# A change to a kernel

A Trainium2 kernel in raw Bass. Each change is traced through the code before it is run; then its result is given, and at the end why.

## The inputs

From the reference program:

~~~python
D_MODEL = 1024
BATCH = 1
SEQ = 256
DEPTH = 1
N_META = 16
SSD_EXPAND = 2
D_INNER = SSD_EXPAND * D_MODEL
SSD_HEADDIM = 64
SSD_HEADS = D_INNER // SSD_HEADDIM
SSD_GROUPS = 4
SSD_HPG = SSD_HEADS // SSD_GROUPS
D_STATE = 128
CONV_K = 4
CONV_DIM = D_INNER + 2 * SSD_GROUPS * D_STATE
CHUNK = 256
DT_MIN = 1e-3
DT_MAX = 1e-1
MLA_HEADS = 16
QK_NOPE = 64
QK_ROPE = 32
V_HEAD = 64
Q_LORA = 384
KV_LORA = 256
ROPE_THETA = 10000.0
Q_BLOCK = 128
N_EXPERTS = 32
TOP_K = 4
D_EXPERT = D_MODEL
SWIGLU_ALPHA = 1.702
SWIGLU_LIMIT = 7.0
MOE_BLOCK = 256
EPS = 1e-5
MLA_EPS = 1e-6
IN_SPLITS = [
    D_INNER,
    D_INNER + CONV_DIM,
    D_INNER + CONV_DIM + SSD_HEADS,
    D_INNER + CONV_DIM + SSD_HEADS + Q_LORA,
    D_INNER + CONV_DIM + SSD_HEADS + Q_LORA + KV_LORA + QK_ROPE,
]
IN_COLS = IN_SPLITS[-1] + 2 * D_MODEL
kernel_name = "meta_ssd_mla_gated_moe_block"
~~~

The reference program's inputs, by name, type and shape:

~~~text
x: float32 [1, 256, 1024]
meta_tokens: float32 [16, 1024]
norm_mix: float32 [1, 1024]
w_in: float32 [1, 1024, 7872]
conv_w: float32 [1, 4, 3072]
conv_b: float32 [1, 3072]
dt_bias: float32 [1, 32]
a_log: float32 [1, 32]
d_skip: float32 [1, 32]
ssd_norm: float32 [1, 2048]
w_ssd_out: float32 [1, 2048, 1024]
q_norm: float32 [1, 384]
w_uq: float32 [1, 384, 1536]
kv_norm: float32 [1, 256]
w_ukv: float32 [1, 256, 2048]
w_o: float32 [1, 1024, 1024]
w_out: float32 [1, 1024, 1024]
norm_ffn: float32 [1, 1024]
w_router: float32 [1, 1024, 32]
b_router: float32 [1, 32]
w_mlp1: float32 [1, 32, 1024, 2048]
b_mlp1: float32 [1, 32, 2048]
w_mlp2: float32 [1, 32, 1024, 1024]
b_mlp2: float32 [1, 32, 1024]
norm_final: float32 [1024]
~~~

## The kernel

This version passes the check below. Parts that the changes do not touch are left out, as marked.

~~~python
import concourse.bass as bass
from concourse import mybir
from contextlib import ExitStack
F32 = mybir.dt.float32
F32R = mybir.dt.float32r
I32 = mybir.dt.int32
U32 = mybir.dt.uint32
ALU = mybir.AluOpType
ACT = mybir.ActivationFunctionType
AX = mybir.AxisListType
P = 128
D = 1024
KD = D // P
NMETA, SEQ = 16, 256
NB = 3
L = NMETA + SEQ
# ... lines 17 to 24 left out
NOPE, ROPE, VH = 64, 32, 64
# ... lines 26 to 28 left out
E = 32
# ... lines 30 to 47 left out
SLOT_OF = {"dkv": 0, "qa": 1, "B": 2, "C": 0, "uq0": 1, "uq1": 2, "ukv": 0, "xs0": 1, "xs1": 2, "xs2": 1, "xs3": 2, "z0": 1}
# ... lines 49 to 52 left out
NSLOT, SLOT = 6, 4096
PIECE = KD * P
NSPLIT = 3
UNIT = 4096
W1_UNITS, W2_UNITS = 4, 2
E_UNITS = W1_UNITS + W2_UNITS
# ... lines 59 to 61 left out
EXTRA_AT = [0, 11264]
# ... lines 63 to 71 left out
def meta_ssd_mla_moe(nc, x, meta, slabs, vecs, rows, wts, b1, b2, out):
    ctx = ExitStack()
    with ctx:
# ... lines 75 to 78 left out
        with ExitStack() as lent:
            for name, at, n in [("hn_lo", 3 * SLOT, KD * L), ("AT_hi", 3 * SLOT + 3072, SEQ),
# ... lines 81 to 84 left out
                if at > end:
                    lent.enter_context(nc.sbuf_tensor(f"before_{name}", [P, at - end], F32))
                overlays[name] = lent.enter_context(nc.sbuf_tensor(name, [P, n], F32R))
                end = at + n
# ... lines 89 to 103 left out
        def w(at, n):
            return work[:, at:at + n]
        def sm(at, n):
            return small[:, at:at + n]
        def v(name, i=0, n=None):
            a, b = VEC[name]
            return vec[:, a + i:(b if n is None else a + i + n)]
# ... lines 111 to 124 left out
        PAIR = 2 * QH
# ... lines 126 to 172 left out
        actT = w(4096, 512).rearrange("p (j t) -> p j t", j=4)
# ... lines 174 to 179 left out
        actT_last = xgT
# ... lines 181 to 218 left out
        w1_in = [sem(f"w1_in{i}") for i in range(W1_UNITS)]
        w1_odd_in = [sem(f"w1_odd_in{i}") for i in range(W1_UNITS)]
        w2_in = [sem(f"w2_in{i}") for i in range(W2_UNITS)]
        extra_in = [sem(f"extra_in{i}") for i in range(len(EXTRA_AT))]
        up_used, down_used = sem("up_used"), sem("down_used")
# ... lines 224 to 257 left out
        down_done, ob_ready, scattered = sem("down_done"), sem("ob_ready"), sem("scattered")
# ... lines 259 to 265 left out
        def slab(name):
            at = SLOT_OF[name] * SLOT
            return ring[:, at:at + SLABS[SLAB[name]][1]]
# ... lines 269 to 285 left out
        w1_sb = [ring[:, s * SLOT:s * SLOT + UNIT] for s in W1_SLOT]
        w1_odd = [w(at, UNIT) for at in ODD_AT]
        w2_sb = [ring[:, s * SLOT:s * SLOT + UNIT] for s in W2_SLOT]
        extra = [w(at, UNIT // 2) for at in EXTRA_AT]
# ... lines 290 to 298 left out
        def _(sp):
# ... lines 300 to 302 left out
            sp.dma_start(xtok[:, 1, :], x[P - NMETA:2 * P - NMETA, :]).then_inc(x_in[1], 16)
            sp.dma_start(xtok[0:TAIL, 2, :], x[2 * P - NMETA:SEQ, :]).then_inc(x_in[2], 16)
            def unit_of(e, u):
                return wts[bass.ds((e * E_UNITS + u) * P, P), :]
            def load_w1(e, u, odd):
                buf, arrival = (w1_odd, w1_odd_in) if odd else (w1_sb, w1_in)
                sp.dma_start(buf[u], unit_of(e, u)).then_inc(arrival[u], 16)
            def load_w2(e, c):
                sp.dma_start(w2_sb[c], unit_of(e, W1_UNITS + c)).then_inc(w2_in[c], 16)
            def load_extra(i):
                half = unit_of(1, W1_UNITS)[:, i * (UNIT // 2):(i + 1) * (UNIT // 2)]
                sp.dma_start(extra[i], half).then_inc(extra_in[i], 16)
            for i, (name, n) in enumerate(SLABS):
                s = SLOT_OF[name]
                turn = NEIGHBOURS[s].index(name)
                if turn:
                    sp.wait_ge(*used[NEIGHBOURS[s][turn - 1]])
                sp.dma_start(slab(name), slabs[:, OFF[i]:OFF[i] + n]).then_inc(slab_in[s], 16)
                if name == "g0":
                    load_w1(1, 0, True)
                elif name == "so2":
                    sp.wait_ge(proj_done, len(UNITS))
                    for i in range(2):
                        sp.dma_start(b1all[i * E:(i + 1) * E, :].rearrange("e (j c) -> e j c", j=2),
                                     b1.rearrange("e (j i c) -> e j i c", j=2, i=2)[:, :, i, :]).then_inc(bias_in, 16)
                    for n in range(2):
                        sp.dma_start(b2all[SLOTS + n * E:SLOTS + (n + 1) * E, :], b2[:, n * 512:(n + 1) * 512]).then_inc(bias_in, 16)
                    load_w1(0, 0, False)
                    load_extra(0)
                elif name == "so3":
                    sp.wait_ge(yn_ready, NX)
                    sp.dma_start(xres[:, 0, :], x[0:P, :]).then_inc(xres_in, 16)
                    sp.dma_start(xres[:, 1, :], x[P:2 * P, :]).then_inc(xres_in, 16)
                    for n in range(2):
                        sp.dma_start(nfin[n], rows[:, D + n * 512:D + (n + 1) * 512]).then_inc(rows_in, 16)
            TURN = 11
            def load_up(e, t, odd):
                for u in range(W1_UNITS):
                    if u < W1_UNITS - 1:
                        sp.wait_ge(up_used, (t - 2) * (W1_UNITS - 1) + u + 1)
                    else:
                        sp.wait_ge(up_done, t - 1)
                    load_w1(e, u, odd)
            def load_down(e, t):
                sp.wait_ge(down_used, t)
                load_w2(e, 0)
                sp.wait_ge(down_done, t)
                load_w2(e, 1)
            sp.wait_ge(*used["so3"])
            load_w1(0, 3, False)
            sp.wait_ge(out_done, 2 * KD)
            load_w1(0, 1, False)
            load_w1(0, 2, False)
            sp.wait_ge(merged, 2 * KD)
            sp.dma_start(nf, rows[:, 0:D]).then_inc(rows_in, 16)
            load_w1(1, 1, True)
            load_w1(1, 2, True)
            load_extra(1)
            sp.wait_ge(*used["wout0"])
            load_w2(0, 0)
            sp.wait_ge(*used["wout1"])
            load_w2(0, 1)
            sp.wait_ge(xn_ready, 4)
            sp.wait_ge(h1_squared, 4)
            sp.wait_ge(h1_kept, 1)
            load_w1(1, 3, True)
            load_up(2, 2, 0)
            load_up(3, 3, 1)
            sp.wait_ge(down_done, 1)
            load_w2(1, 1)
            load_w2(2, 0)
            load_up(4, 4, 0)
            sp.wait_ge(down_done, 2)
            load_w2(2, 1)
            with sp.Fori(1, TURN) as i:
                for odd in (0, 1):
                    e = 2 * i + odd
                    load_up(e + 3, e + 3, 1 - odd)
                    load_down(e + 1, e + 1)
            for e in range(2 * TURN, E - 3):
# ... lines 383 to 392 stand in the diff
                    load_down(0, r * E)
                    with sp.Fori(0, E // 2 - 1) as i:
                        for odd in (0, 1):
                            e = 2 * i + odd
                            load_up(e + 2, r * E + e + 2, odd)
                            load_down(e + 1, r * E + e + 1)
                    load_down(E - 1, r * E + E - 1)
            for n in range(2):
                sp.wait_ge(y0_ready, n + 1)
                sp.dma_start(out[0:P, n * 512:(n + 1) * 512], fin[:, 0, n * 512:(n + 1) * 512]).then_inc(y_out, 16)
            sp.wait_ge(y_out, 64)
        @block.gpsimd
        def _(pool):
            steps = 0
            def link(ins):
                nonlocal steps
                steps += 1
                ins.then_inc(pool_step, 1)
                pool.wait_ge(pool_step, steps)
            link(pool.memset(shifted[:, :], 0.0))
            pool.affine_select(out=shifted[:, :], in_=shifted[:, :], pattern=[[-1, 2 * P]], compare_op=ALU.not_equal, fill=1.0,
                               base=P - NMETA, channel_multiplier=1).then_inc(consts_ready, 1)
            pool.memset(sm(0, 16), 0.0)
            pool.memset(As[:, :], 0.0)
            pool.memset(mid[:, 2, :], 0.0).then_inc(meta_zero, 1)
            pool.memset(xraw[:, :, 0:3], 0.0).then_inc(zeros_ready, 1)
            pool.wait_ge(consts_ready, 1)
            pool.tensor_tensor(ident2[:, :], ident[:, 0:E + 1], ident[:, E:2 * E + 1], ALU.add)
            link(pool.memset(ones[:, :], 1.0))
            link(pool.memset(tri[:, :], 1.0))
            link(pool.affine_select(out=tri[:, 0:P], in_=tri[:, 0:P], pattern=[[1, P]], compare_op=ALU.is_ge, fill=0.0,
                                    base=0, channel_multiplier=-1))
            link(pool.memset(keymask[:, :], 0.0))
            link(pool.affine_select(out=keymask[:, L - P:L], in_=keymask[:, L - P:L], pattern=[[-1, P]],
                                    compare_op=ALU.is_ge, fill=NEG, base=0, channel_multiplier=1))
            link(pool.iota(iota_slot[:, :], pattern=[[1, SLOTS]], base=0, channel_multiplier=0,
                           allow_small_or_imprecise_dtypes=True))
            pool.iota(iota_e[:, :], pattern=[[1, E]], base=0, channel_multiplier=0,
                      allow_small_or_imprecise_dtypes=True).then_inc(consts_ready, 1)
            for c in range(NX):
                pool.wait_ge(proj_read, U["z", c] + 1)
                link(pool.tensor_scalar(ztanh[:, c % 2, :], ztanh[:, c % 2, :], 1.0, None, ALU.add))
                if c:
                    pool.wait_ge(y2_ready, c)
                pool.tensor_tensor(zw, ztanh[:, c % 2, :], zcopy[:, c % 2, :], ALU.mult).then_inc(zw_ready, 1)
            pool.wait_ge(diff_ready, NX)
            pool.wait_ge(diff2_ready, NX)
            pool.memset(PW[:, :, :], -1.0).then_inc(moe_zero, 1)
            for c in range(NX):
                pool.wait_ge(y2_hi_ready, c + 1)
                pool.tensor_tensor(y2_lo[:, c, :], y2T[:, c, :], y2_hi[c], ALU.subtract).then_inc(y2_lo_ready, 1)
            pool.wait_ge(merged, 2 * KD)
            pool.memset(wpad[:, :, :], 0.0).then_inc(moe_zero, 1)
            pool.wait_ge(rows_in, 48)
            for b in range(2):
                for n in range(2):
                    half = slice(n * 512, (n + 1) * 512)
                    pool.wait_ge(h1_ready, 2 * b + n + 1)
                    pool.tensor_tensor(xn[:, b, half], h1[:, b, half], nf[:, half], ALU.mult).then_inc(xn_ready, 1)
                pool.wait_ge(xn_ready, 2 * b + 2)
                pool.wait_ge(rsn_ready, b + 1)
                pool.tensor_scalar(xn[:, b, :], xn[:, b, :], rsh[:, b:b + 1], None, ALU.mult).then_inc(xn_scaled, 1)
        @block.scalar
        def _(a):
            a.wait_ge(meta_zero, 1)
            for b in ORDER:
                n = BLOCKS[b][1]
                a.wait_ge(x_in[b], 16 if b else 32)
                a.activation(junk[0:n, b, :], xtok[0:n, b, :], ACT.Square, accum_out=ssx[0:n, b:b + 1]).then_inc(x_squared, 1)
            def unit(kind, i):
                u = U[kind, i]
                a.wait_ge(proj_done, u + 1)
                return bank[u % 2]
            def hn_hi_of(i):
                a.wait_ge(hnN_ready, i + 1)
                a.activation(hn_hi[:, 4 * i:4 * i + 4, :], hnN[:, 4 * i:4 * i + 4, :], ACT.Copy).then_inc(hn_hi_ready, 1)
            def hi_of(p):
                a.wait_ge(*arrived(PIECES[p][0]))
                if p >= NSPLIT:
                    a.wait_ge(*PIECES[p - NSPLIT][2])
# ... lines 473 to 573 left out
            def diff2_of(c):
# ... lines 575 to 577 left out
                for b, (lo, at) in enumerate(DECAY_AT):
                    col = b * HEADS_S + 2 * c + 1
                    last = a.activation(decay[:, c % 2, 1, at:at + SEQ - lo], bank[4][:, lo:SEQ], ACT.Relu,
# ... lines 581 to 655 left out
            def expert_round(r):
# ... lines 657 to 660 left out
                def actT_of(t, actT=actT):
                    a.wait_ge(act_trans, t + 1)
                    a.activation(actT[:, :, :].rearrange("p j t -> p (j t)"), bank[7][:, :], ACT.Copy,
                                 scale=0.5).then_inc(actT_ready, 1)
                def ob_of(t, at=6):
                    a.wait_ge(down_done, t + 1)
                    a.activation(ob[:, :], bank[at][:, :], ACT.Copy).then_inc(ob_ready, 1)
                def step(t, gathers, routing):
# ... lines 669 to 676 left out
                    if not gathers:
                        actT_of(t + 1, actT_last)
# ... lines 679 to 684 left out
                step(t0, True, r is FIRST)
# ... lines 686 to 688 left out
                if r is FIRST:
                    cm.append(a.value_load(cmax_i[0:1, 0:1], min_val=0, max_val=SEQ))
                ob_of(t0 + E - 1, 4)
            FIRST = 0
            cm = []
            a.wait_ge(count_ready, 1)
            expert_round(FIRST)
# ... lines 696 to 713 left out
        def _(d):
# ... lines 715 to 728 left out
            def rsqrt(y, val, tmp, done=None):
# ... lines 730 to 735 left out
                if done is None:
# ... lines 737 to 797 left out
            for at in (KVL + ROPE, KVL + 2 * ROPE):
                d.tensor_tensor(ckk[:, :, at:at + 16], kr[:, 0], kr[:, 1], ALU.subtract)
                d.tensor_tensor(ckk[:, :, at + 16:at + ROPE], kr[:, 2], kr[:, 3], ALU.add)
# ... lines 801 to 817 left out
            def silu_of(c):
                d.wait_ge(conv_tanh, c + 1)
                at = slice(NMETA, L) if 4 <= c < 8 else slice(0, L)
                dst = BT[:, c, :] if c < 4 else CT[:, c - 4, :] if c < 8 else xT[:, c - 8, :]
                d.scalar_tensor_tensor(dst, convt[:, c % 2, at], 1.0, conv[:, c % 3, at], ALU.add,
# ... lines 823 to 884 left out
            for at in (E, 3 * E):
                last = d.tensor_tensor(AT_hi[at:at + E, :], AT[at:at + E, :], AT_hi[at:at + E, :], ALU.subtract)
# ... lines 887 to 928 left out
            def diff_of(c):
# ... lines 930 to 932 left out
                for b, (lo, at) in enumerate(DECAY_AT):
                    col = b * HEADS_S + 2 * c
                    last = d.tensor_scalar(decay[:, c % 2, 0, at:at + SEQ - lo], bank[2][:, lo:SEQ], As[:, col:col + 1],
# ... lines 936 to 986 left out
            for u in range(PSO - PG):
# ... lines 988 to 991 left out
                chunks = [] if g is None else range(CHUNKS_PER_GROUP * g, CHUNKS_PER_GROUP * (g + 1))
                if stage is not None:
# ... lines 994 to 998 left out
                elif stage == 1:
                    newton(rs, val, tmp)
                    newton(rs, val, tmp)
                elif stage == 2:
# ... lines 1003 to 1071 left out
            def expert_round(r, first):
# ... lines 1073 to 1083 left out
                def pick(e, link, gathers):
                    again(hot_ready, t0 + e)
                    link(d.tensor_copy(pw[:, :], PW[:, 0:2, bass.ds(e, 1)].rearrange("p i o -> p (i o)")))
                    if gathers is not None:
# ... lines 1088 to 1126 left out
                if first:
# ... lines 1128 to 1161 left out
        def _(pe):
# ... lines 1163 to 1243 left out
            def chunk_products():
                pe.wait_ge(conv_fin, 8)
                pe.wait_ge(kpeT_ready, 2)
                for g in range(GROUPS):
                    ps = bank[4 + g]
                    for (t0, n), (lo, at) in zip(BLOCKS, DECAY_AT):
                        last = mm(ps[0:n, at:at + SEQ - lo], BT[:, g, t0:t0 + n], CT[:, g, lo:SEQ])
# ... lines 1251 to 1276 left out
            def q_head(h):
                if h:
                    pe.wait_ge(qT_ready, h)
                at = PAIR * (h // 2) + NOPE * (h % 2)
                for b in range(2):
                    last = pe.transpose(bank[7][:, b * P:(b + 1) * P], q_sb[:, b, at:at + P], ident[:, :])
# ... lines 1283 to 1301 left out
            def pv_pair(i):
# ... lines 1303 to 1306 left out
                for b, rows, lo, at, cols in ((0, P, 0, 0, SEQ), (1, P, P, 2 * P, P), (1, TAIL, P - 32, 3 * P, 32),
                                              (2, TAIL, SEQ - 32, 3 * P + 32, 32)):
                    for j in range(2):
                        last = mm(bank[3][j * VH:(j + 1) * VH, lo:lo + cols], V[0:rows, b, (2 * i + j) * VH:(2 * i + j + 1) * VH],
                                  pT[0:rows, j, at:at + cols], at == 0, b == 2)
# ... lines 1312 to 1358 left out
            for c in range(NX):
# ... lines 1360 to 1373 left out
                for b, ((_, n), (lo, at)) in enumerate(zip(BLOCKS, DECAY_AT)):
                    for j in range(2):
                        last = mm(bank[3 + 2 * (c % 2)][j * VH:(j + 1) * VH, lo:SEQ], xdt[0:n, c % 2, b, j * VH:(j + 1) * VH],
                                  decay[0:n, c % 2, j, at:at + SEQ - lo], b == 0, b == NB - 1)
# ... lines 1378 to 1401 left out
            def wout_unit(b, n, ks):
                for k in ks:
                    if (b, n) == (0, 0) and k >= KD - 2:
                        pe.wait_ge(merged, KD + k + 1)
                    elif (b, n, k) == (0, 0, 0):
# ... lines 1407 to 1415 left out
            def logits(b, n):
                if b == 0 and n == 0:
                    pe.wait_ge(wr_ready, 1)
                pe.wait_ge(xnT_ready, 2 * b + n + 1)
                for k in range(4 * n, 4 * n + 4):
                    last = mm(bank[4 + b][:, 0:E], xnT[:, b, k, :], v("w_router", k * E, E), k == 0, k == KD - 1)
                if n:
                    last.then_inc(logits_done, 1)
            wout_unit(0, 0, range(KD)).then_inc(wout_done, 1)
            wout_unit(0, 1, range(KD)).then_inc(wout_done, 1)
            h1_transposes(0, 0)
            wout_unit(1, 0, range(KD)).then_inc(wout_done, 1)
            h1_transposes(0, 1)
            wout_unit(1, 1, range(0, 3))
            logits(0, 0)
            logits(0, 1)
            h1_transposes(1, 0)
            wout_unit(1, 1, range(3, KD)).then_inc(wout_done, 1)
            logits(1, 0)
            h1_transposes(1, 1)
            def keep_h1(b, n):
                return mm(bank[2 * b + n][:, :], ident[:, :], h1[:, b, n * 512:(n + 1) * 512], True, False)
            keep_h1(0, 0)
            logits(1, 1)
            keep_h1(0, 1)
            keep_h1(1, 0)
            pe.wait_ge(mask_ready, 1)
            mm(bank[6][:, 0:E], tri[:, 0:P], mask[:, 0, :])
            mm(bank[6][:, E:2 * E], ones[:, :], mask[:, 0, :], True, False)
            pe.wait_ge(mask_ready, 2)
            mm(bank[6][:, E:2 * E], tri[:, 0:P], mask[:, 1, :], False, True).then_inc(pos_done, 1)
            mm(bank[5][:, 0:E], ones[:, :], mask[:, 0, :], True, False)
            mm(bank[5][:, 0:E], ones[:, :], mask[:, 1, :], False, True).then_inc(pos_done, 1)
            keep_h1(1, 1).then_inc(h1_kept, 1)
            def weights_trans():
                pe.wait_ge(route_ready, 1)
                pe.wait_ge(actT_ready, 1)
                for b in range(2):
                    last = pe.transpose(bank[7][:, b * P:(b + 1) * P], wpad[:, b, :], ident[:, :])
                last.then_inc(w_trans, 1)
            def down_bias():
                pe.wait_ge(wT_ready, 1)
                pe.wait_ge(bias_in, 64)
                for b in range(2):
                    for n in range(2):
                        rows = slice(SLOTS + n * E, SLOTS + (n + 1) * E)
                        mm(bank[2 * b + n][:, :], wTs[rows, b * P:(b + 1) * P], b2all[rows, :], False, False)
            def gather(t):
                pe.wait_ge(hot_ready, t + 1)
                for b in range(2):
                    for j in range(2):
                        last = mm(bank[7][j * SLOTS:(j + 1) * SLOTS, :], hot[:, b, :], xn[:, b, j * 512:(j + 1) * 512], b == 0, b == 1)
                last.then_inc(gather_done, 1)
            def gather_trans(t):
                pe.wait_ge(xg_ready, t + 1)
                for j in range(4):
                    last = pe.transpose(bank[7][:, j * P:(j + 1) * P], xg[:, j * P:(j + 1) * P], ident[:, :])
                last.then_inc(xg_trans, 1)
            def act_transposes(t):
                pe.wait_ge(act_ready, t + 1)
                for j in range(4):
                    last = pe.transpose(bank[7][:, j * P:(j + 1) * P], act[:, j * P:(j + 1) * P], ident[:, :])
                last.then_inc(act_trans, 1)
            def scatter(t, scat=scat, stop=False):
                pe.wait_ge(ob_ready, t + 1)
                pe.wait_ge(scat_ready, t + 1)
                for b in range(2):
                    for n in range(2):
                        rows = slice(n * SLOTS, (n + 1) * SLOTS)
                        last = mm(bank[2 * b + n][:, :], scat[rows, b * P:(b + 1) * P], ob[rows, :], False, stop)
                    if stop:
                        last.then_inc(scattered, 1)
            def hot_transposes(t, to=6):
                pe.wait_ge(hotw_ready, t + 1)
                for b in range(2):
                    last = pe.transpose(bank[to][:, b * P:(b + 1) * P], hotw[:, b, :, :].rearrange("p i s -> p (i s)"), ident[:, :])
                last.then_inc(scat_trans, 1)
            def up_bias(t):
                pe.wait_ge(bsel_ready, t + 1)
                for j in range(2):
# ... lines 1496 to 1508 stand in the diff
                            last = mm(bank[4 + i][j * SLOTS:(j + 1) * SLOTS, :],
                                      xgT[:, k % 4, (k // 4) * SLOTS:(k // 4 + 1) * SLOTS],
                                      weights[k // 2][:, at:at + 512], False, k == KD - 1)
# ... lines 1512 to 1533 stand in the diff
                                  halves[k // 2][:, at:at + 512], k == 0, k == KD - 1)
                    if k == 3:
                        last.then_inc(down_used, 1)
                last.then_inc(down_done, 1)
            def expert_round(r):
                t0, pair0 = r * E, r * (E // 2)
                def step(t, pair, odd, gathers, scatters, routing, first=None):
                    def between(k):
                        if k == 2:
                            act_transposes(t)
                        elif k == 4:
                            if scatters:
                                scatter(t - 1, scat_last if t is t0 else scat)
                            hot_transposes(t)
                            if routing:
                                weights_trans()
                        elif k == 6 and gathers:
                            pe.wait_ge(actT_ready, t + 1)
                            if routing:
                                pe.wait_ge(wT_ready, 1)
# ... lines 1554 to 1569 stand in the diff
                def last_transposes(t):
                    act_transposes(t)
                    pe.wait_ge(up_read, t + 1)
                    hot_transposes(t, 5)
                gather(t0)
                if r is not FIRST:
                    pe.wait_ge(ob_ready, t0)
                    pe.wait_ge(up_read, t0)
                    pe.wait_ge(scat_ready, t0)
                else:
                    pe.wait_ge(bias_in, 64)
# ... lines 1581 to 1587 stand in the diff
                    step(1, 1, 0, True, True, False, first=1)
                    step(2, 1, 1, True, True, False)
                else:
                    step(t0, pair0, 1, True, True, False)
                with pe.Fori(1 if r is FIRST else 0, E // 2 - 2) as i:
                    step(t0 + 2 * i + 1, pair0 + i + 1, 0, True, True, False)
                    step(t0 + 2 * i + 2, pair0 + i + 1, 1, True, True, False)
                step(t0 + E - 3, pair0 + E // 2 - 1, 0, True, True, False)
                step(t0 + E - 2, pair0 + E // 2 - 1, 1, False, True, False)
# ... lines 1597 to 1603 stand in the diff
            expert_round(FIRST)
            with pe.If(cm[0] > SLOTS):
                with pe.Fori(1, SEQ // SLOTS) as r:
                    expert_round(r)
                pe.wait_ge(ob_ready, E * (SEQ // SLOTS))
                pe.wait_ge(scat_ready, E * (SEQ // SLOTS))
            scatter(E - 1, scat_last, True)
def pack_slabs(inp):
    import numpy as np
    w_in, w_ukv = inp["w_in"][0], inp["w_ukv"][0].reshape(KVL, MH, NOPE + VH)
    def rows(a):
        return a.reshape(-1, P, a.shape[1]).transpose(1, 0, 2).reshape(P, -1)
    parts = {"dkv": np.concatenate([w_in[:, DT0:DT0 + HEADS_S], w_in[:, KV0:KV0 + KVL + ROPE]], axis=1),
             "qa": w_in[:, QA0:QA0 + QL], "B": w_in[:, B0:B0 + 512], "C": w_in[:, C0:C0 + 512],
             "ukv": np.concatenate([w_ukv[:, :, :NOPE].reshape(KVL, -1), w_ukv[:, :, NOPE:].reshape(KVL, -1)], axis=1)}
    uq = inp["w_uq"][0].reshape(QL, MH // 2, 2, QH)
    uq = np.concatenate([uq[:, :, 0], uq[:, :, 1, NOPE:], uq[:, :, 1, :NOPE]], axis=2).reshape(QL, -1)
    for i in range(2):
        parts[f"uq{i}"] = uq[:, 768 * i:768 * (i + 1)]
        parts[f"wo{i}"] = inp["w_o"][0][:, 512 * i:512 * (i + 1)]
        parts[f"wout{i}"] = inp["w_out"][0][:, 512 * i:512 * (i + 1)]
    for i in range(4):
        parts[f"xs{i}"] = w_in[:, XS0 + 512 * i:XS0 + 512 * (i + 1)]
        parts[f"z{i}"] = w_in[:, Z0 + 512 * i:Z0 + 512 * (i + 1)]
        parts[f"g{i}"] = w_in[:, G0 + 512 * i:G0 + 512 * (i + 1)]
        parts[f"so{i}"] = inp["w_ssd_out"][0][:, 256 * i:256 * (i + 1)]
    return np.concatenate([rows(parts[name]) for name, _ in SLABS], axis=1)
def pack_experts(inp):
    import numpy as np
    up = inp["w_mlp1"][0].reshape(E, W1_UNITS, 2, P, 2, 512, 2).transpose(0, 1, 3, 2, 4, 6, 5).reshape(E, W1_UNITS, P, UNIT)
    down = inp["w_mlp2"][0].reshape(E, W2_UNITS, 4, P, D).transpose(0, 1, 3, 2, 4).reshape(E, W2_UNITS, P, UNIT)
    return np.concatenate([up, down], axis=1).reshape(E * E_UNITS * P, UNIT)
def pack_vectors(inp):
    import numpy as np
    def cols(a):
        return a.reshape(-1, P).T
    pos = np.arange(L, dtype=np.float32)
    inv = np.float32(10000.0) ** (-np.arange(0, ROPE, 2, dtype=np.float32) / np.float32(ROPE))
    ang = np.concatenate([pos[:, None] * inv[None, :], np.zeros((NB * P - L, 16), np.float32)])
    angq = ang[NMETA:L].reshape(2, P, 16).transpose(1, 0, 2).reshape(P, -1)
    blocks = {
        "norm_mix": cols(inp["norm_mix"][0]), "norm_ffn": cols(inp["norm_ffn"][0]),
        "conv_w": np.roll(inp["conv_w"][0].reshape(4, 24, P), 8, axis=1).transpose(2, 1, 0).reshape(P, -1),
        "conv_b": np.roll(cols(inp["conv_b"][0]), 8, axis=1), "ssd_norm": cols(inp["ssd_norm"][0]),
        "d_skip": cols(np.repeat(inp["d_skip"][0], 64)), "q_norm": cols(inp["q_norm"][0]),
        "kv_norm": cols(inp["kv_norm"][0]),
        "cos": np.cos(ang).reshape(NB, P, 16).transpose(1, 0, 2).reshape(P, -1),
        "sin": np.sin(ang).reshape(NB, P, 16).transpose(1, 0, 2).reshape(P, -1),
        "cosq": np.cos(angq), "sinq": np.sin(angq),
        "w_router": inp["w_router"][0].reshape(KD, P, E).transpose(1, 0, 2).reshape(P, -1),
    }
    for name in ("dt_bias", "a_log", "b_router"):
        blocks[name] = np.broadcast_to(inp[name][0][None, :], (P, E))
    return np.concatenate([blocks[name] for name in VEC], axis=1).astype(np.float32)
def kernel(**inputs):
    import numpy as np
    import concourse.bacc as bacc
    from concourse.bass_utils import run_bass_kernel_spmd
    inp = {k: np.asarray(a) for k, a in inputs.items()}
    arrays = {
        "x": inp["x"][0], "meta": inp["meta_tokens"], "slabs": pack_slabs(inp), "vecs": pack_vectors(inp),
        "rows": np.broadcast_to(np.concatenate([inp["norm_ffn"][0], inp["norm_final"]])[None, :], (P, 2 * D)),
        "wts": pack_experts(inp), "b1": inp["b_mlp1"][0].reshape(E, 2, 512, 2).transpose(0, 1, 3, 2).reshape(E, 2 * DE),
        "b2": inp["b_mlp2"][0],
    }
    arrays = {f"{k}_dram": np.ascontiguousarray(a) for k, a in arrays.items()}
    nc = bacc.Bacc("TRN2", target_bir_lowering=False, num_devices=1, dynamic_dma_scratch_size=1024)
    args = [nc.dram_tensor(k, a.shape, mybir.dt.from_np(a.dtype), kind="ExternalInput").ap() for k, a in arrays.items()]
    out = nc.dram_tensor("out_dram", (SEQ, D), F32, kind="ExternalOutput").ap()
    meta_ssd_mla_moe(nc, *args, out)
    r = run_bass_kernel_spmd(nc, [arrays], core_ids=[0])
    return r.results[0]["out_dram"].reshape(1, SEQ, D)
~~~

## The check

Each version is built for the chip and then run in the instruction-level simulator with its race detector on. The run must end, and the outputs must be finite and agree with the reference within bounds. A version can fail by a data race, a semaphore race, a deadlock, NaN or inf, wrong values, a read of memory that it has not written, or a refusal by the build. The simulator fills memory that was never written with NaN and refuses most reads of bytes that still belong to an earlier tile.

## Change 1, to the kernel above

~~~diff
--- before.py
+++ after.py
@@ -383,10 +383,15 @@
                 load_down(e + 1, e + 1)
                 load_up(e + 3, e + 3, (e + 1) % 2)
             load_down(E - 2, E - 2)
-            load_down(E - 1, E - 1)
+            sp.wait_ge(up_used, (E - 2) * (W1_UNITS - 1) + 1)
+            sp.dma_start(w1_sb[0], unit_of(E - 1, W1_UNITS)).then_inc(w1_in[0], 16)
+            sp.wait_ge(up_used, (E - 2) * (W1_UNITS - 1) + 2)
+            for at, n, arrival in ((0, 2048, w1_in[1]), (2048, 1024, extra_in[0]), (3072, 1024, extra_in[1])):
+                sp.dma_start(w1_sb[1][:, at:at + n], unit_of(E - 1, W1_UNITS + 1)[:, at:at + n]).then_inc(arrival, 16)
             sp.wait_ge(count_ready, 1)
             cm = sp.value_load(cmax_i[0:1, 0:1], min_val=0, max_val=SEQ)
             with sp.If(cm > SLOTS):
+                sp.wait_ge(down_done, E)
                 with sp.Fori(1, SEQ // SLOTS) as r:
                     load_up(0, r * E, 0)
                     load_up(1, r * E + 1, 1)
@@ -1496,13 +1501,14 @@
                     for i in range(2):
                         mm(bank[4 + i][j * SLOTS:(j + 1) * SLOTS, :], bsel[i * E:(i + 1) * E, :],
                            b1all[i * E:(i + 1) * E, j * 512:(j + 1) * 512], True, False)
-            def up(t, pair, odd, between):
+            def up(t, pair, odd, between, later=False):
                 pe.wait_ge(xgT_ready, t + 1)
                 weights, arrival = (w1_odd, w1_odd_in) if odd else (w1_sb, w1_in)
                 for k in range(KD):
                     between(k)
                     if k % 2 == 0:
-                        pe.wait_ge(arrival[k // 2], 16 * (pair + 1))
+                        extra_use = 1 if later and not odd and k < 4 else 0
+                        pe.wait_ge(arrival[k // 2], 16 * (pair + 1 + extra_use))
                     for i in range(2):
                         for j in range(2):
                             at = k % 2 * 2048 + j * 1024 + i * 512
@@ -1512,22 +1518,28 @@
                     if k % 2 and k < KD - 1:
                         last.then_inc(up_used, 1)
                 last.then_inc(up_done, 1)
-            def down(t, to=6, actT=actT, between=None, first=None):
+            def down(t, to=6, actT=actT, between=None, first=None, later=False, last=False):
                 halves = [w2_sb[0][:, 0:UNIT // 2], w2_sb[0][:, UNIT // 2:UNIT], w2_sb[1][:, 0:UNIT // 2], w2_sb[1][:, UNIT // 2:UNIT]]
                 if first == 1:
                     halves[0:2] = extra
+                if last:
+                    halves = [w1_sb[0][:, 0:UNIT // 2], w1_sb[0][:, UNIT // 2:UNIT], w1_sb[1][:, 0:UNIT // 2], w1_sb[1][:, UNIT // 2:UNIT]]
                 pe.wait_ge(actT_ready, t + 1)
                 if between is None:
                     pe.wait_ge(scat_ready, t + 1)
                 for k in range(KD):
                     if between is not None and k == 4:
                         between()
-                    if k == 4:
-                        pe.wait_ge(w2_in[1], 16 * (t + 1))
+                    if last and k in (0, 4):
+                        pe.wait_ge(w1_in[k // 4], 16 * (E // 2 + 1))
+                    elif last and k >= 6:
+                        pe.wait_ge(extra_in[k - 6], 32)
+                    elif k == 4:
+                        pe.wait_ge(w2_in[1], 16 * t if later else 16 * (t + 1))
                     elif first == 1 and k in (0, 2):
                         pe.wait_ge(extra_in[k // 2], 16)
                     elif k == 0:
-                        pe.wait_ge(w2_in[0], 16 if first == 0 else 16 * t)
+                        pe.wait_ge(w2_in[0], 16 if first == 0 else 16 * (t - 1) if later else 16 * t)
                     for j in range(2):
                         at = k % 2 * 1024 + j * 512
                         last = mm(bank[to][j * SLOTS:(j + 1) * SLOTS, :], actT[:, k % 4, (k // 4) * SLOTS:(k // 4 + 1) * SLOTS],
@@ -1554,16 +1566,16 @@
                             gather(t + 2)
                     pe.wait_ge(up_read, t + 1)
                     up_bias(t + 1)
-                    up(t + 1, pair, odd, between)
+                    up(t + 1, pair, odd, between, later=r is not FIRST)
                     if gathers:
                         gather_trans(t + 2)
                     if routing:
                         down_bias()
                     if gathers:
-                        down(t, first=first)
+                        down(t, first=first, later=r is not FIRST)
                     else:
                         pe.wait_ge(scat_ready, t + 1)
-                        down(t, between=lambda: last_transposes(t + 1))
+                        down(t, between=lambda: last_transposes(t + 1), later=r is not FIRST)
                 def first_between(k):
                     if k == 6:
                         gather(t0 + 1)
@@ -1581,7 +1593,7 @@
                     pe.wait_ge(count_ready, 1)
                 up_bias(t0)
                 gather_trans(t0)
-                up(t0, pair0, 0, first_between)
+                up(t0, pair0, 0, first_between, r is not FIRST)
                 gather_trans(t0 + 1)
                 if r is FIRST:
                     step(0, 0, 1, True, False, True, first=0)
@@ -1597,7 +1609,7 @@
                 if r is FIRST:
                     cm.append(pe.value_load(cmax_i[0:1, 0:1], min_val=0, max_val=SEQ))
                 pe.wait_ge(up_read, t0 + E)
-                down(t0 + E - 1, 4, actT_last, lambda: scatter(t0 + E - 2))
+                down(t0 + E - 1, 4, actT_last, lambda: scatter(t0 + E - 2), later=r is not FIRST, last=r is FIRST)
             FIRST = 0
             pe.wait_ge(xn_scaled, 2)
             cm = []
~~~

### Trace

Step 1, the hunks.
- Hunk 1 (SP queue): `load_down(E - 1, E - 1)` is replaced by four DMAs into `w1_sb[0]` and `w1_sb[1]`, gated by `up_used`. They increment `w1_in[0]`, `w1_in[1]`, `extra_in[0]` and `extra_in[1]`. The `If` gains `sp.wait_ge(down_done, E)`.
- Hunk 2 (PE `up`): new parameter `later`, which adds one arrival to the waits on even units 0 and 1.
- Hunk 3 (PE `down`): new parameters `later` and `last`, a new `halves` list in `w1_sb`, and new waits on `w1_in`, `extra_in` and `w2_in`.
- Hunk 4 (`step`): passes `later=r is not FIRST`.
- Hunk 5: the first `up` of a round gets `later`.
- Hunk 6: the round's final `down` gets `later` and `last=r is FIRST`.

Step 2, the SP gates. `up` increments `up_used` at k = 1, 3, 5, so three per expert. After k = 1 of expert 30 it stands at 3*30 + 1 = 91, and the new wait is (32 - 2)*3 + 1 = 91. Expert 30 is even and reads `w1_sb`, so at 91 unit 0 has been read. At 92, k = 3 is done and unit 1 has been read. Does expert 31 read `w1_sb`? It is odd and takes `w1_odd`. The overwrites therefore come after the last readers; the increments sit on the matmuls themselves, and matmuls complete in program order.

Step 3, which bytes arrive. `unit_of(E - 1, W1_UNITS)` is the first down unit of expert 31, and `W1_UNITS + 1` is the second. The second is cut at columns 0:2048, 2048:3072 and 3072:4096. A down matmul at k reads `halves[k // 2]` at k % 2 * 1024. So k = 4, 5 read 0:2048, k = 6 reads 2048:3072, and k = 7 reads 3072:4096. This matches the three pieces and their semaphores.

Step 4, the arrival counts for expert 31. Even experts 0, 2, ..., 30 make 16 loads, so `w1_in[0]` and `w1_in[1]` reach 256 and the new loads bring them to 272. The PE waits for 16 * (16 + 1) = 272. Each `extra_in` had one load of 16 and then gets a second, giving 32, the value waited for. Can two DMAs in flight share one of these semaphores? The load to 272 is issued after expert 30's k = 1 or k = 3, which had already waited for 256. The first `extra_in` increments precede expert 1's down, long before. These counts are sound.

Step 5, later rounds. In the first round `w2_in[1]` now gets 31 loads (experts 0 to 30), so global expert t needs 16*t. `w2_in[0]` gets 30, because expert 1's first half comes through `extra`, so t needs 16*(t - 1). For t = 32 the values are 512 and 496, and both match. Even expert 32 has pair 16, so units 0 and 1 need 16*(16 + 1 + 1) = 288 = 272 + 16, while units 2 and 3 need 272. The reload of `w1_sb[0]` waits on `down_done` >= 32, which the final down increments, and that down depends on nothing inside the SP `If`. This closes.

Step 6, the control flow inside `down`. The signature is now `def down(t, to=6, actT=actT, between=None, first=None, later=False, last=False)`. The loop body assigns the same name:
`last = mm(bank[to][j * SLOTS:(j + 1) * SLOTS, :], ...)`.
Is the flag read again after that assignment? Yes: `if last and k in (0, 4)` and `elif last and k >= 6` are evaluated in Python on every trip of `for k in range(KD)`. The parameter and the instruction handle are one local variable.

Step 7, the first call by hand. `step(0, 0, 1, True, False, True, first=0)` traces `down(0, first=0, later=False)` with `last` False.
- Before the loop: `if last` is false, so `halves` stays in `w2_sb`.
- k = 0: `last` is False, so the first branch is skipped. k is not 4 and `first` is not 1, so `pe.wait_ge(w2_in[0], 16)` is emitted. Two matmuls follow, and `last` becomes what `mm` returns.
- k = 1 to 3: no branch adds a wait. At k = 3, `last.then_inc(down_used, 1)` shows that the value is an instruction handle and not False or None.
- k = 4: `last and k in (0, 4)` holds, so the PE emits `pe.wait_ge(w1_in[4 // 4], 16 * (E // 2 + 1))`, which is `w1_in[1]` >= 272. The intended `w2_in[1]` >= 16 branch is never reached.
- k = 6, 7: waits on `extra_in[0]` and `extra_in[1]` >= 32 are emitted as well.

The body of `mm` is left out, but the handle takes `.then_inc` and is an ordinary object. Nothing printed makes such a handle false.

Step 8, can `w1_in[1]` reach 272 while the PE stands in expert 0's down? By then the PE has run `up` for experts 0 and 1, so `up_used` is 6 and `up_done` at most 2. SP has loaded expert 0's unit 1 (16). `load_up(2, 2, 0)` waits for `up_used` >= 1, 2, 3 and `up_done` >= 1, so it passes and gives 32. `load_up(3, 3, 1)` waits for 4, 5, 6 and `up_done` >= 2 and fills `w1_odd`. Next comes `sp.wait_ge(down_done, 1)`. Only the end of `down(0)` increments `down_done`, and the PE is parked at k = 4 of that very call. `w1_in[1]` stays at 32, far below 272. PE waits on SP and SP waits on PE.

Step 9, could another failure be met earlier? The matmuls of k = 0 to 3 in `down(0)` read `w2_sb[0]` behind `w2_in[0]` >= 16, which `load_w2(0, 0)` gives. The read of `w2_sb[1]` at k = 4 has lost its `w2_in[1]` wait, but it lies behind the wait that is never met. The final expert's call with `last=True` has the proper behaviour at every k, because a handle and True act alike; it is not reached. The new operands are SBUF slices of the same shape and dtype as before, so nothing suggests a refusal.

Step 10, weighing. The offsets, counts and reuse gates of the new scheme agree. The name `last` serves as both flag and loop variable, so every ordinary down from expert 0 on asks for `w1_in[1]` >= 272. That happens on every schedule, before any output is written. The forecast is a hang with the PE in expert 0's down and SP waiting on `down_done`.

Verdict before the run: it deadlocks (chance of passing: 2 in 100).

### Result

The version deadlocked.

~~~text
DeadlockException: Deadlock detected!
simulate(): machine quiescent with 39 timeline(s) still parked — deadlock:
  core 0 I-156: parked on SemWait { wait: SyncWait { sync_type: semaphore, id: 233, ant_name: Some("down_done"), wait_mode: sem_ge_imm, wait_value: Some(1), wait_reg: None }, receive_overhead_ns: 0 }
  core 0 I-1773: parked on SemWait { wait: SyncWait { sync_type: semaphore, id: 233, ant_name: Some("down_done"), wait_mode: sem_ge_imm, wait_value: Some(1), wait_reg: None }, receive_overhead_ns: 8 }
  core 0 I-3339: parked on SemWait { wait: SyncWait { sync_type: semaphore, id: 229, ant_name: Some("scat_trans"), wait_mode: sem_ge_reg, wait_value: None, wait_reg: Some("DVE_tmp_3287") }, receive_overhead_ns: 7 }
  core 0 I-6760: parked on SemWait { wait: SyncWait { sync_type: semaphore, id: 119, ant_name: Some("w1_in1"), wait_mode: sem_ge_imm, wait_value: Some(272), wait_reg: None }, receive_overhead_ns: 29 }
[cut]
~~~

## Trying a fix

Steps 6 to 8 found it: the third parked line, `w1_in1` at `wait_value: Some(272)`, is the PE in `down(0)` at k = 4, and two others await `down_done` 1. The matmul handle needs its own name, leaving the flag `last` untouched by the loop.

~~~diff
--- before.py
+++ after.py
@@ -1543,9 +1543,9 @@
                     for j in range(2):
                         at = k % 2 * 1024 + j * 512
-                        last = mm(bank[to][j * SLOTS:(j + 1) * SLOTS, :], actT[:, k % 4, (k // 4) * SLOTS:(k // 4 + 1) * SLOTS],
+                        product = mm(bank[to][j * SLOTS:(j + 1) * SLOTS, :], actT[:, k % 4, (k // 4) * SLOTS:(k // 4 + 1) * SLOTS],
                                   halves[k // 2][:, at:at + 512], k == 0, k == KD - 1)
                     if k == 3:
-                        last.then_inc(down_used, 1)
-                last.then_inc(down_done, 1)
+                        product.then_inc(down_used, 1)
+                product.then_inc(down_done, 1)
             def expert_round(r):
                 t0, pair0 = r * E, r * (E // 2)
~~~

Ordinary downs now wait on `w2_in[1]` again, and only the first round's final down asks for 272 and 32. Counts recheck: 30 loads give `w2_in[0]` 480 at expert 30, 31 give `w2_in[1]` 496. The overwrites follow `up_used` 91 and 92, after the last reads of both units. The first fault could hide a race in the final down or the later rounds, but the printed gates and counts close there, so passing is likely. Chance of passing: 90 in 100.

The patched version passed the check.

The pass confirms that the waits of the first round, its final `down` included, can be met, and the race detector reported nothing in that run; it was not run on a chip. The patch cures the fault, adds no wait beyond the change's own and gives up no part of it. The counts for the `If` rounds are not proven, as no output shows that they ran. One slip: "the third parked line" is the fourth printed one, I-6760.

## Why change 1 failed

An ordinary Python rule decides the case: a parameter and a local assignment of the same name are one variable for the whole call. Before the change `down` had no such parameter, so `last` was only ever the matmul handle and no wait depended on it.

A chip would hang too (not run). The wait is in the program and cannot be met, and the Trainium skill's page "Debugging Trainium Hangs" lists unsatisfiable semaphore waits among the usual causes.

The trace in hindsight. The forecast was right, and by the real cause. Step 6 decided it by seeing that flag and handle share the name `last`; steps 7 and 8 turned that into a wait that cannot be met.

Step 7 rested on the left-out body of `mm` for the handle being truthy; the parked wait settles that. The counts of steps 2 to 5 recompute: 91 and 92, 272, 32, 512 and 496, 288. The patched version keeps these lines, so its pass supports the first-round counts; whether that run entered the `If` rounds is not shown.

To carry over. When a change adds a flag parameter to a builder function, check every assignment to that name in the body, above all inside a loop that reads the flag again on a later trip, and trace which waits every later trip emits; here the second trip emits none, and the wrong wait comes at k = 4.
